# A change to a kernel

A Trainium2 kernel in raw Bass. Each change is traced through the code before it is run; then its result is given, and at the end why.

## The inputs

From the reference program:

~~~python
D_MODEL = 1024
BATCH = 1
SEQ = 512
DEPTH = 4
N_MIXERS = 3
N_A_LAYERS = (DEPTH + 2) // 3
N_B_LAYERS = (DEPTH + 1) // 3
N_C_LAYERS = DEPTH // 3
HEAD_DIM = 64
EPS = 1e-6
A_GROUPS = ((128, 1), (512, 4), (2048, 16))
A_N_GROUPS = len(A_GROUPS)
A_HEADS = 8
A_BLOCK = 128
A_IN = 3 * A_N_GROUPS * A_HEADS * HEAD_DIM
A_OUT = A_HEADS * HEAD_DIM
B_HEADS = 16
B_KV_HEADS = 4
B_IDX_HEADS = 8
B_IDX_DIM = 64
B_TOPK_MAX = 256
B_BLOCK = 128
B_SPLITS = (B_HEADS * HEAD_DIM, B_KV_HEADS * HEAD_DIM, B_KV_HEADS * HEAD_DIM,
            B_IDX_HEADS * B_IDX_DIM, B_IDX_DIM, B_IDX_HEADS)
B_IN = sum(B_SPLITS)
B_OUT = B_HEADS * HEAD_DIM
C_HEADS = 8
C_KDIM = 128
C_VDIM = 128
C_CONV = 4
C_CHUNK = 64
C_CONV_CH = 2 * C_HEADS * C_KDIM + C_HEADS * C_VDIM
C_SPLITS = (C_CONV_CH, C_HEADS * C_VDIM, C_HEADS, C_HEADS)
C_IN = sum(C_SPLITS)
C_OUT = C_HEADS * C_VDIM
D_FF = 4 * D_MODEL
NUM_BUCKETS = 32
MAX_DISTANCE = 2048
A_BIAS_COLS = A_N_GROUPS * A_HEADS
def setup_inputs(seed: int = 0) -> dict:
    key = jax.random.key(seed)
    ks = jax.random.split(key, 21)
    def nrm(k, shape, scale):
        return jax.random.normal(k, shape, jnp.float32) * scale
    def gain(k, shape):
        return 1.0 + 0.05 * jax.random.normal(k, shape, jnp.float32)
    dt = jnp.exp(jax.random.uniform(ks[20], (N_C_LAYERS, C_HEADS), jnp.float32, math.log(1e-3), math.log(1e-1)))
    return {
        'x': nrm(ks[0], (BATCH, SEQ, D_MODEL), 1.0),
        'rel_bias': nrm(ks[1], (NUM_BUCKETS, N_BIAS_COLS), 0.5),
        'norm_mix': gain(ks[2], (DEPTH, D_MODEL)),
        'norm_mlp': gain(ks[3], (DEPTH, D_MODEL)),
        'mlp_w1': nrm(ks[4], (DEPTH, D_MODEL, D_FF), D_MODEL ** -0.5),
        'mlp_w2': nrm(ks[5], (DEPTH, D_FF, D_MODEL), D_FF ** -0.5),
        'a_w_in': nrm(ks[6], (N_A_LAYERS, D_MODEL, A_IN), D_MODEL ** -0.5),
        'a_q_gain': gain(ks[7], (N_A_LAYERS, HEAD_DIM)),
        'a_k_gain': gain(ks[8], (N_A_LAYERS, HEAD_DIM)),
        'a_w_out': nrm(ks[9], (N_A_LAYERS, A_OUT, D_MODEL), A_OUT ** -0.5),
        'b_w_in': nrm(ks[10], (N_B_LAYERS, D_MODEL, B_IN), D_MODEL ** -0.5),
        'b_q_gain': gain(ks[11], (N_B_LAYERS, HEAD_DIM)),
        'b_k_gain': gain(ks[12], (N_B_LAYERS, HEAD_DIM)),
        'b_w_out': nrm(ks[13], (N_B_LAYERS, B_OUT, D_MODEL), B_OUT ** -0.5),
        'c_w_in': nrm(ks[14], (N_C_LAYERS, D_MODEL, C_IN), D_MODEL ** -0.5),
        'c_conv_w': nrm(ks[15], (N_C_LAYERS, C_CONV, C_CONV_CH), C_CONV ** -0.5),
        'c_a_log': jnp.log(jax.random.uniform(ks[16], (N_C_LAYERS, C_HEADS), jnp.float32, 1.0, 16.0)),
        'c_dt_bias': jnp.log(jnp.expm1(dt)),
        'c_o_gain': gain(ks[17], (N_C_LAYERS, C_VDIM)),
        'c_w_out': nrm(ks[18], (N_C_LAYERS, C_OUT, D_MODEL), C_OUT ** -0.5),
    }
def setup_inputs(seed=0):
    import zlib
    import numpy as np
    out = dict(_drawn_inputs(seed))
    spreads = {}
    factors = {'a_q_gain': 4.203, 'a_k_gain': 4.045, 'b_q_gain': 8.0, 'b_k_gain': 8.0, 'c_o_gain': 3.905}
    for name, (base, spread) in spreads.items():
        noise = np.random.default_rng([zlib.crc32(name.encode()), seed]).standard_normal(out[name].shape)
        drawn = base * np.exp(spread * noise) if base else spread * noise
        out[name] = __import__('jax').numpy.asarray(drawn.astype(out[name].dtype))
    for name, factor in factors.items():
        out[name] = (out[name] * factor).astype(out[name].dtype)
    return out
~~~

## The kernel

This version passes the check below. Parts that the changes do not touch are left out, as marked.

~~~python
import math
from contextlib import ExitStack
import concourse.bass as bass
import numpy as np
from concourse import mybir
F32 = mybir.dt.float32
F32R = mybir.dt.float32r
ALU = mybir.AluOpType
ACT = mybir.ActivationFunctionType
AX = mybir.AxisListType
P = 128
TOK = 512
NB = TOK // P
DM = 1024
# ... lines 15 to 18 left out
CW = 256
EPS = 1e-6
HD = 64
A_HEADS, A_GROUPS = 8, ((128, 1), (512, 4), (2048, 16))
A_PAIRS = A_HEADS // 2
B_HEADS, B_KV, B_IDX = 16, 4, 8
# ... lines 25 to 27 left out
BIAS_COLS = len(A_GROUPS) * A_HEADS + B_HEADS
# ... lines 29 to 42 left out
B_EARLY = (21, 8)
# ... lines 44 to 78 left out
def trunk(nc, x_in, rel_bias, params, c_gates, masks, bucket_rows, bias_mask, mlp_w1, mlp_w2,
          a_w_in, a_w_out, b_w_in, b_w_out, c_w_in, c_w_out, out, layers=range(DEPTH)):
    CHUNKS = [c for c in plan() if c[1] in layers]
# ... lines 82 to 94 left out
    with ExitStack() as ctx:
        def sb(name, shape, dt=F32):
            return ctx.enter_context(nc.sbuf_tensor(name, shape, dt))
        def sem(name):
            return ctx.enter_context(nc.semaphore(name))
# ... lines 100 to 113 left out
        arena = sb("arena", [P, ARENA])
# ... lines 115 to 130 left out
        bank = [ctx.enter_context(nc.psum_tensor(f"bank{k}", [P, TOK], F32)) for k in range(8)]
# ... lines 132 to 143 left out
        copied = sem("copied")
        qsq_raw, ki_ready, gate_z = sem("qsq_raw"), sem("ki_ready"), sem("gate_z")
# ... lines 146 to 151 left out
        pt_done, pt_copied, pv_done = sem("pt_done"), [sem(f"pt_copied{s}") for s in range(2)], sem("pv_done")
        rinv_done, rinv_spread, rinv_copied = sem("rinv_done"), sem("rinv_spread"), sem("rinv_copied")
        y_done = sem("y_done")
# ... lines 155 to 160 stand in the diff
        as_done, al_done, ap_done, ar_done = sem("as_done"), sem("al_done"), sem("ap_done"), sem("ar_done")
        an_done, at_turned, at_copied = sem("an_done"), sem("at_turned"), sem("at_copied")
        apv_done, ao_done = sem("apv_done"), sem("ao_done")
# ... lines 164 to 187 left out
        q_first, copy_first, at_q, at_c = {}, {}, 0, 0
        for i in layers:
            q_first[i], copy_first[i] = at_q, at_c
# ... lines 191 to 193 left out
        for n, c in enumerate(CHUNKS):
            stage, i = c[:2]
            li = list(layers).index(i)
            for j in range(tile0[n + 1] - tile0[n]):
# ... lines 198 to 200 left out
                elif stage in ("ao", "bo"):
                    evac.append((x_added, added(li, False) + (tile0[n + 1] - tile0[n]) * c[2] + j + 1))
                elif stage == "mlp":
                    q, k = divmod(k, 16)
                    evac.append((None, None) if k < 8 else (x_added, added(li, True) + 8 * q + k - 8 + 1))
                elif stage in ("aqk", "bq", "bk"):
# ... lines 207 to 229 left out
        bw = part(NB * B_IDX).rearrange("p (b n) -> p b n", b=NB)
        score = {b: part(P * (b + 1)) for b in (1, 2, 3)}
# ... lines 232 to 236 left out
        bqi = [part(TOK) for _ in range(4)]
        bki = part(TOK)
        bw_row = part(TOK)
        brelu = [bpt[k // 2][:, k % 2, :] for k in range(6)]
# ... lines 241 to 263 left out
        m_decay, m_last = cmask[:, 0, :], cmask[:, 1, :]
        m_level = [cmask[:, 2 + k, :] for k in range(LEVELS)]
        gz, ge, gu, gl_, gd, gr = (m.rearrange("p c n -> p (c n)")[0:C_HEADS, :] for m in (*atl, Tm, Um, Wm))
        def by_block(m):
# ... lines 268 to 276 stand in the diff
        def flat(m):
            return m.rearrange("p c n -> p (c n)")
        def bk4(k):
            return bank[k][:].rearrange("p (c n) -> p c n", c=NB)
# ... lines 281 to 298 left out
        def b_fill(s):
            first, share = B_EARLY
            return max(0, share * (s - first)), max(0, min(96, share * (s - first + 1)))
        def b_ended(i, s):
            lo, hi = b_fill(s)
            tiles = [(n, t) for n in (chunk_at["bo", i, 0], chunk_at["bo", i, 1]) for t in range(tile0[n], tile0[n + 1])]
            return [x for k, x in enumerate(tiles) if lo < 12 * k + 12 <= hi]
# ... lines 306 to 423 left out
        def _(pool):
            def split(n, value=None):
# ... lines 426 to 428 left out
                for c in range(0, CT, 2):
                    k = slice(c, c + 2)
                    ins = nc.gpsimd.tensor_tensor(w_lo[s][:, k, :], raw[s][:, k, :], w_hi[s][:, k, :].bitcast(F32),
                                                  ALU.subtract)
                ins.then_inc(w_lo_done, 1)
# ... lines 434 to 436 left out
            def qk_scale(kind, Q, dst):
                pool.wait_ge(qrs_done, Q + 1)
                nc.gpsimd.tensor_tensor(dst, dst, mem[kind]["rs"], ALU.mult).then_inc(qk_ready, 1)
            def mixer_a(i):
                U0, Q = first_a[i], q_first[i]
                def weights_scaled(u):
                    pool.wait_ge(ar_done, U0 + u + 1)
                    for half in range(2):
                        t = al[u % 4][:, half, 0:P * a_blocks(u)]
                        c = 2 * (u % A_PAIR_UNITS) + half
                        nc.gpsimd.tensor_scalar(t, t, a_stat(u // A_PAIR_UNITS, 2)[:, c:c + 1], None,
                                                ALU.mult).then_inc(an_done, 1)
# ... lines 449 to 469 left out
            def mixer_b(i):
                n0, Q = first_chunk["bkw", i], q_first[i]
                def masked(u):
                    f, z, b = b_unit(u)
                    t, n = b_masked(u), P * (b + 1)
                    pool.wait_ge(bbias_loaded[f % 2], 32 * (f // 2 + 1))
                    pool.wait_ge(mask_ready, 4 - b)
                    if t >= 2:
# ... lines 478 to 492 stand in the diff
                for u in range(B_UNITS):
                    f, z, b = b_unit(u)
                    if b:
# ... lines 496 to 503 left out
            def mixer_c(i):
# ... lines 505 to 507 left out
                for h in range(C_HEADS):
                    pool.wait_ge(at_done, h + 1)
                    for k in range(1, LEVELS):
                        if k > 3:
                            pool.wait_ge(w_done, 6 * h + k - 3)
                        nc.gpsimd.tensor_tensor(atl[k % 3], at, m_level[k].unsqueeze(1).to_broadcast([P, NB, P]),
                                                ALU.mult).then_inc(atl_done, 1)
# ... lines 515 to 521 left out
            for i in layers:
# ... lines 523 to 525 left out
                elif KINDS[i] == 1:
# ... lines 527 to 538 left out
        def _(act):
            def rounding(n, raw_v=None, lin_v=None):
# ... lines 541 to 546 left out
                nc.scalar.activation(w_hi[s][:], raw[s][:], ACT.Copy).then_inc(w_hi_done, 1)
# ... lines 548 to 550 left out
            def prepare(m, c, x0):
                act.wait_ge(x_added, x0 + c + 1)
                gain = norm_gain(m) + c
                nc.scalar.activation(h_hi[:, c, :], x[:, c, :], ACT.Copy, scale=par[:, gain:gain + 1]).then_inc(hh_done, 1)
# ... lines 555 to 557 left out
            def norm(m, kind):
                act.wait_ge(norm_sum, m + 1)
                attention = kind in (0, 1)
                if attention:
                    nc.scalar.activation(em, stat_bank[:], ACT.Identity, bias=eps2_col[:], scale=EPS / DM)
                    cols = rs_col[:, 0:2 * NB if kind == 0 else NB]
                    ins = nc.scalar.activation(cols, bank[6][:, 0:2 * NB if kind == 0 else NB], ACT.Ln,
                                               bias=eps_col[:], scale=1.0 / DM)
                if kind != 0:
                    ins = nc.scalar.activation(rs, stat_bank[:], ACT.Ln, bias=eps_col[:], scale=1.0 / DM)
                ins.then_inc(ln_done, 1)
                act.wait_ge(ln_done, m + 1)
                if attention:
                    ins = nc.scalar.activation(cols, cols, ACT.Exp, scale=-0.5)
                if kind != 0:
                    ins = nc.scalar.activation(rs, rs, ACT.Exp, scale=-0.5)
                ins.then_inc(rs_done, 1)
# ... lines 575 to 582 left out
            def hidden(j, g):
# ... lines 584 to 588 left out
                nc.scalar.activation(g_hi[:, j, :], gsq[j % 2], ACT.Copy).then_inc(gh_done, 1)
# ... lines 590 to 611 left out
            def copy_tile(t, dst, src, **kw):
                act.wait_ge(lin_done, t + 1)
                nc.scalar.activation(dst, src, ACT.Copy, **kw).then_inc(copied, 1)
# ... lines 615 to 618 left out
            def qk_tile(kind, t, Q, dst, gain, query):
# ... lines 620 to 629 left out
                nc.scalar.activation(blocks(dst), src, ACT.Copy, scale=par[:, gain:gain + 1]).then_inc(q_evac, 1)
            def values(t, c, dst, far=False):
                act.wait_ge(lin_done, t + 1)
                for z in range(2):
                    b = 2 * (t % 2) + z
                    r = b + (NB if far else 0)
                    ins = nc.scalar.activation(dst[:, b, c:c + CW], lin_bank[t % 2][:, CW * z:CW * z + CW], ACT.Copy,
                                               scale=rs_col[:, r:r + 1])
                ins.then_inc(copied, 1)
            def qk_rms(kind, Q):
# ... lines 640 to 643 left out
                nc.scalar.activation(r, stat_bank[:], ACT.Ln, scale=1.0 / HD).then_inc(qln_done, 1)
                act.wait_ge(qln_done, Q + 1)
                nc.scalar.activation(r, r, ACT.Exp, scale=-0.5).then_inc(qrs_done, 1)
# ... lines 647 to 654 left out
            def mixer_a(li, i):
# ... lines 656 to 697 left out
                for s in range(A_UNITS + 6):
# ... lines 699 to 705 left out
                    if z == 2 and f:
                        act.wait_ge(aclamp_done, F0 + f)
                        nc.scalar.activation(asg, adl, ACT.Exp, scale=-1.0).then_inc(aexp_done, 1)
                    part(2 * s)
                    if 2 <= s < A_UNITS + 2 and s - 2 >= 3 * A_PAIR_UNITS:
# ... lines 711 to 713 left out
                        nc.scalar.activation(apt[u % 3], bank[4 + u % 2][:], ACT.Copy).then_inc(at_copied, 1)
                    part(2 * s + 1)
                    if z == 4 and f:
                        act.wait_ge(ay_done, F0 + f)
                        nc.scalar.activation(g_hi[:, f - 1, :], o_near[(f - 1) % 2], ACT.Copy).then_inc(yh_done, 1)
            def mixer_b(li, i):
                n0, Q = first_chunk["bkw", i], q_first[i]
                t0 = tile0[n0]
                def load_bias(f):
                    if f >= 2:
                        act.wait_ge(l_done, 8 * (f - 1))
                    for half in range(2):
                        row = 3 * A_HEADS + 8 * (f // 4) + f % 4 + 4 * half
                        src = bass.AP(bias_dram.tensor, row * RW, [[1, P], [1, TOK]])
# ... lines 728 to 738 stand in the diff
                        act.wait_ge(l_done, 2 * u + half + 1)
                        t = bl[u % 4][:, half, 0:P * (b + 1)]
                        c = 2 * b + half
                        nc.scalar.activation(t, t, ACT.Exp, bias=b_stat(f, 0)[:, c:c + 1], scale=-1.0,
                                             accum_out=b_stat(f, 1)[:, c:c + 1]).then_inc(p_done, 1)
                def copy_turned(u):
# ... lines 745 to 748 left out
                    nc.scalar.activation(bpt[u % 3][:, 0, 0:n], bank[4][:, 0:n], ACT.Copy).then_inc(pt_copied[0], 1)
# ... lines 750 to 752 left out
                copy_tile(t0, bki, lin_bank[t0 % 2][:])
                copy_tile(t0 + 1, by_block(bw_row[0:B_IDX, :]), reversed_blocks(lin_bank[1][0:B_IDX, :]),
                          scale=float(B_IDX) ** -0.5)
# ... lines 756 to 761 stand in the diff
                        act.wait_ge(iw_turned, 1)
                        nc.scalar.activation(bw.rearrange("p b n -> p (b n)"), bank[4][:, 0:NB * B_IDX],
                                             ACT.Copy).then_inc(iw_ready, 1)
                dst = bk + bq
                for k in range(12):
                    t = t0 + 6 + k
                    for z in range(4):
                        if (k, z) in INDEX_AT:
                            for p in (INDEX_AT[k, z], INDEX_AT[k, z] + 1):
                                index_relu(p)
# ... lines 772 to 780 left out
                for s in range(B_UNITS + 6):
# ... lines 782 to 788 left out
                    if z == 2 and f:
                        act.wait_ge(rinv_spread, f)
                        act.wait_ge(y_done, f - 1) if f > 1 else act.wait_ge(qk_ready, Q + 10)
                        nc.scalar.activation(brs, stat_bank[:], ACT.Copy).then_inc(rinv_copied, 1)
                    if z == 3 and f:
                        act.wait_ge(y_done, f)
                        nc.scalar.activation(g_hi[:, f - 1, :], byf, ACT.Copy).then_inc(yh_done, 1)
# ... lines 796 to 798 left out
            def c_tanh(i, items):
                for h, k in items:
# ... lines 801 to 806 left out
                    else:
                        act.wait_ge(copied, copy_first[i] + 2 + 4 * h + 4)
                        src = cg[h % 2]
                    nc.scalar.activation(cth[n % 2], src, ACT.Tanh).then_inc(tanh_done, 1)
            def mixer_c(li, i):
# ... lines 812 to 817 left out
                act.wait_ge(copied, copy_first[i] + 1)
                nc.scalar.activation(beta_row[C8, :], beta_row[C8, :], ACT.Tanh, scale=0.5).then_inc(gate_exp, 1)
# ... lines 820 to 823 left out
                nc.scalar.activation(ge, ge, ACT.Exp, scale=-1.0).then_inc(gate_exp, 1)
# ... lines 825 to 829 left out
                nc.scalar.activation(flat(gc_col), bank[2][:, 0:32], ACT.Copy).then_inc(cols_copied, 1)
                nc.scalar.activation(flat(beta_col), bank[3][:, 0:32], ACT.Copy).then_inc(cols_copied, 1)
# ... lines 832 to 849 left out
                def norms(h):
                    for k in range(2):
                        act.wait_ge(cln_done, 2 * h + k + 1)
                        nc.scalar.activation(crs[k], crs[k], ACT.Exp, scale=-0.5).then_inc(crs_done, 1)
# ... lines 854 to 857 left out
                for h in range(C_HEADS):
# ... lines 859 to 864 left out
                    nc.scalar.activation(Tm, bk4(2), ACT.Copy).then_inc(t_init, 1)
                    for k in range(1, LEVELS):
                        act.wait_ge(w_done, 6 * h + k)
                        nc.scalar.activation(Wm, bk4(3), ACT.Copy).then_inc(w_copied, 1)
# ... lines 869 to 873 left out
                    nc.scalar.activation(wt, bk4(4), ACT.Copy, scale=-1.0).then_inc(wt_copied, 1)
                    for c in range(NB):
                        act.wait_ge(vn_done, 4 * h + c + 1)
                        nc.scalar.activation(vn[c % 2], bk4(5)[:, c, :], ACT.Copy).then_inc(vn_copied, 1)
# ... lines 878 to 890 left out
                    nc.scalar.activation(ors, bank[3][:], ACT.Ln, bias=eps_col[:], scale=1.0 / P).then_inc(oln_done, 1)
                    act.wait_ge(oln_done, h + 1)
                    nc.scalar.activation(ors, ors, ACT.Exp, scale=-0.5).then_inc(ors_done, 1)
                    act.wait_ge(y32_done, h + 1)
                    nc.scalar.activation(g_hi[:, h, :], on, ACT.Copy).then_inc(yh_done, 1)
# ... lines 896 to 903 left out
            nc.scalar.activation(par[:, G_AQ:G_AQ + 2], par[:, G_AQ:G_AQ + 2], ACT.Copy, scale=-HD ** -0.5).then_inc(scaled, 1)
            nc.scalar.activation(par[:, G_BQ:G_BQ + 1], par[:, G_BQ:G_BQ + 1], ACT.Copy, scale=-HD ** -0.5).then_inc(scaled, 1)
            nc.scalar.activation(par[:, G_CONV:NPARAM], par[:, G_CONV:NPARAM], ACT.Copy, scale=0.5).then_inc(scaled, 1)
# ... lines 907 to 922 left out
        def _(dve):
            def sum_square(m, c):
# ... lines 925 to 929 left out
                nc.vector.tensor_tensor(ss, sq[0] if c == 1 else ss, sq[c % 2], ALU.add).then_inc(ss_added, 1)
            def low_x(m, c):
                gain = norm_gain(m) + c
                dve.wait_ge(hh_done, 8 * m + c + 1)
                nc.vector.scalar_tensor_tensor(h_lo[:, c, :], x[:, c, :], par[:, gain:gain + 1],
                                               h_hi[:, c, :].bitcast(F32), ALU.mult, ALU.subtract).then_inc(hl_done, 1)
            def residual(t0, x0, m):
                for c in range(CT + 1):
                    if c < CT:
                        dve.wait_ge(lin_done, t0 + c + 1)
                        nc.vector.tensor_tensor(x[:, c, :], x[:, c, :], lin_bank[(t0 + c) % 2][:],
                                                ALU.add).then_inc(x_added, 1)
# ... lines 942 to 945 left out
            def hidden(t, g):
                for j in range(8):
# ... lines 948 to 950 left out
                    nc.vector.scalar_tensor_tensor(relu_t[j % 2], lin_bank[j % 2][:], 0.0, rs, ALU.max,
                                                   ALU.mult).then_inc(relu_done, 1)
# ... lines 953 to 955 left out
            def mlp(li, i, m):
                T, G, X = tile0[first_chunk["mlp", i]], 8 * QUARTERS * li, added(li, True)
                dve.wait_ge(rs_done, 2 * li + 2)
                with dve.Fori(0, QUARTERS - 1) as q:
# ... lines 960 to 962 left out
                    for c in range(CT):
                        dve.wait_ge(lin_done, t[8 + c + 1])
                        nc.vector.tensor_tensor(x[:, c, :], x[:, c, :], lin_bank[c % 2][:], ALU.add).then_inc(x_added, 1)
# ... lines 966 to 969 left out
            def add_eps(kind, Q, query):
# ... lines 971 to 980 left out
                nc.vector.tensor_tensor(blocks(sq_), blocks(sq_), e, ALU.add).then_inc(qsq_done, 1)
            def mixer_a(li, i):
# ... lines 983 to 1020 left out
                def mixed(f):
# ... lines 1022 to 1025 left out
                    nc.vector.tensor_scalar(asg, asg, 1.0, None, ALU.add).then_inc(amix_step, 1)
# ... lines 1027 to 1029 left out
                    nc.vector.tensor_tensor(near, near, asg, ALU.mult).then_inc(amix_step, 1)
                    dve.wait_ge(amix_step, M + 4)
                    nc.vector.tensor_tensor(near, near, far, ALU.add).then_inc(ay_done, 1)
# ... lines 1033 to 1036 left out
                def part(G):
                    for stage, k, n, t in a_ended(i, G):
# ... lines 1039 to 1041 left out
                        elif stage == "ao":
                            dve.wait_ge(lin_done, t + 1)
                            nc.vector.tensor_tensor(x[:, j, :], x[:, j, :], lin_bank[j % 2][:], ALU.add).then_inc(x_added, 1)
# ... lines 1045 to 1069 left out
                        clamped(f - 1)
                    if z == 4 and f:
                        low(f - 1)
            def mixer_b(li, i):
# ... lines 1074 to 1094 stand in the diff
                    for _ in rounds:
                        dve.wait_ge(topk_step, step[0])
                        nc.vector.max(best, score[b]).then_inc(topk_step, 1)
                        dve.wait_ge(topk_step, step[0] + 1)
                        nc.vector.match_replace(out=score[b], in_to_replace=best, in_values=score[b],
                                                imm_value=TAKEN).then_inc(topk_step, 1)
                        step[0] += 2
                    if ROUNDS - 1 in rounds:
                        dve.wait_ge(topk_step, step[0])
                        nc.vector.tensor_scalar(score[b], score[b], TAKEN / 1.5, -MASKED, ALU.is_gt,
                                                ALU.mult).then_inc(mask_ready, 1)
                def logits(u):
# ... lines 1107 to 1115 left out
                    for half in range(2):
                        bias = btm[b_masked(u) % 2][:, half, 0:n] if b else bbias[f % 2][:, half, TOK - n:TOK]
                        c = 2 * b + half
                        nc.vector.tensor_tensor_reduce(
                            out=bl[u % 4][:, half, 0:n], in0=bank[2 + half][:, 0:n], in1=bias, scale=1.0,
                            scalar=-TAKEN, op0=ALU.add, op1=ALU.min,
# ... lines 1122 to 1131 left out
                def outputs(f):
                    dve.wait_ge(pv_done, 4 * f + 4)
                    dve.wait_ge(rinv_copied, f + 1)
                    nc.vector.tensor_tensor(by_block(byf), reversed_blocks(bank[6][:]), reversed_blocks(brs),
                                            ALU.mult).then_inc(y_done, 1)
# ... lines 1137 to 1157 stand in the diff
                        outputs(f - 1)
                    if s < B_UNITS:
                        logits(s)
                    if 2 <= s < B_UNITS + 2:
# ... lines 1162 to 1166 left out
                    for n, t in b_ended(i, s):
                        j = t - tile0[chunk_at["bo", i, 0]]
                        dve.wait_ge(lin_done, t + 1)
                        nc.vector.tensor_tensor(x[:, j, :], x[:, j, :], lin_bank[t % 2][:], ALU.add).then_inc(x_added, 1)
            def c_copy(i, h, k):
                dve.wait_ge(lin_done, tile0[first_chunk["chd", i]] + 4 * h + k + 1)
                b = lin_bank[k % 2][:]
                if k < 3:
# ... lines 1175 to 1177 left out
                    nc.vector.tensor_tensor(cx[t % 2], b, rs, ALU.mult).then_inc(copied, 1)
                else:
                    nc.vector.scalar_tensor_tensor(cg[h % 2], b, 0.5, rs, ALU.mult, ALU.mult).then_inc(copied, 1)
            def conv_steps(i, h, k, steps):
                t = 3 * h + k
                y, xt = cy[h % 2][k], cx[t % 2]
                for s in steps:
                    w = par[:, G_CONV + (3 - s) * 3 * C_HEADS + k * C_HEADS + h:][:, 0:1]
                    if s == 0:
                        dve.wait_ge(copied, copy_first[i] + 2 + 4 * h + k + 1)
                        nc.vector.tensor_scalar(y, xt, w, None, ALU.mult).then_inc(conv_step, 1)
                    else:
                        dve.wait_ge(conv_step, 3 * t + s)
                        nc.vector.scalar_tensor_tensor(y[:, s:], xt[:, :TOK - s], w, y[:, s:], ALU.mult,
                                                       ALU.add).then_inc(conv_step if s < 3 else conv_done, 1)
            def silu(h, k):
# ... lines 1194 to 1196 left out
                nc.vector.scalar_tensor_tensor(y, cth[n % 2], 1.0, y, ALU.add, ALU.mult).then_inc(silu_done, 1)
            def c_gates_steps(i):
                step = [0]
                C8 = slice(0, C_HEADS)
                def link(ins):
                    step[0] += 1
                    ins.then_inc(gate_step, 1)
                    dve.wait_ge(gate_step, step[0])
                dve.wait_ge(lin_done, tile0[first_chunk["cab", i]] + 1)
                nc.vector.tensor_tensor(beta_row[C8, :], lin_bank[0][C8, :], rs[C8, :], ALU.mult).then_inc(copied, 1)
                dve.wait_ge(lin_done, tile0[first_chunk["cab", i]] + 2)
                nc.vector.tensor_tensor(gz, lin_bank[1][C8, :], rs[C8, :], ALU.mult).then_inc(copied, 1)
                dve.wait_ge(copied, copy_first[i] + 2)
                dve.wait_ge(cmask_loaded, 32)
                nc.vector.tensor_scalar(gz, gz, gate_in[C8, 1:2], None, ALU.add).then_inc(gate_z, 1)
# ... lines 1212 to 1215 left out
                nc.vector.tensor_scalar(gu, ge, 1.0, None, ALU.add).then_inc(gate_ln, 1)
# ... lines 1217 to 1228 left out
                for c in range(NB):
                    ins = nc.vector.tensor_tensor_scan(gc_row[C8, P * c:P * c + P], ones[C8, :], gr[:, P * c:P * c + P],
                                                       0.0, ALU.mult, ALU.add)
                ins.then_inc(gates_ready, 1)
            def mixer_c(li, i):
# ... lines 1234 to 1250 left out
                def normed(h):
                    dve.wait_ge(crs_done, 2 * h + 2)
                    nc.vector.scalar_tensor_tensor(flat(qn), cy[h % 2][0], float(P) ** -0.5, crs[0], ALU.mult, ALU.mult)
                    nc.vector.tensor_tensor(flat(kn), cy[h % 2][1], crs[1], ALU.mult).then_inc(qkn_done, 1)
                def keys_scaled(h):
# ... lines 1256 to 1260 left out
                    nc.vector.tensor_tensor(k_dec, bk4(4), spread(k_decay, h), ALU.mult).then_inc(kv_scaled, 1)
                def spread(col, h):
                    return col[:, :, h:h + 1].to_broadcast([P, NB, P])
                beside = {1: ((0, (0, 1, 2)),), 2: ((1, None), (0, (3,))), 3: ((1, (0, 1)),), 4: ((1, (2, 3)),),
# ... lines 1265 to 1267 left out
                for h in range(C_HEADS):
                    nxt = h + 1 < C_HEADS
                    dve.wait_ge(grow_done, h + 1)
                    for c in range(NB):
                        ins = nc.vector.scalar_tensor_tensor(decay[:, c, :], bk4(2)[:, c, :], gc_col[:, c, h:h + 1],
                                                             m_decay, ALU.subtract, ALU.add)
                    ins.then_inc(age_done, 1)
# ... lines 1275 to 1278 left out
                    nc.vector.tensor_tensor(at, bk4(6), decay, ALU.mult).then_inc(at_raw, 1)
                    dve.wait_ge(at_raw, h + 1)
                    nc.vector.tensor_tensor(at, at, bk4(3), ALU.mult).then_inc(at_done, 1)
                    dve.wait_ge(at_done, h + 1)
                    nc.vector.tensor_tensor(Um, at, m_level[0].unsqueeze(1).to_broadcast([P, NB, P]),
                                            ALU.mult).then_inc(level0_done, 1)
# ... lines 1285 to 1287 left out
                    nc.vector.tensor_tensor(qkd, bk4(7), decay, ALU.mult).then_inc(qkd_done, 1)
# ... lines 1289 to 1331 left out
            for k in range(3):
                a, z = TOK * k, min(RW, TOK * k + TOK)
                ins = nc.vector.tensor_tensor(bias_rows[0:BIAS_COLS, a:z], bank[(2, 3, 6)[k]][0:BIAS_COLS, 0:z - a],
# ... lines 1335 to 1357 left out
        def _(pe):
            def product(n, t, acts, kt, lo, hi, act_sem, act0, tok):
# ... lines 1360 to 1364 left out
                if tok is None or tok == "wide":
                    cols = slice(P * j, P * j + P)
                    first = 0 if tok is None else kt * (P * (tile0[n + 1] - tile0[n]) * CHUNKS[n][2] // DM)
# ... lines 1368 to 1384 left out
                lo, hi = lo * len(steps) // 24, hi * len(steps) // 24
# ... lines 1386 to 1410 left out
            def out_proj(li, i):
# ... lines 1412 to 1424 left out
                for k in range(4):
                    for j in range(2):
                        lo = 24 * (kt - 1) // kt if k == 0 else 0
# ... lines 1428 to 1469 left out
            def mixer_a(li, i):
                U0, F0, Q, Y = first_a[i], first_pair[i], q_first[i], y_first[i]
                def tile(stage, k, n, t, lo, hi, act_sem=None):
# ... lines 1473 to 1476 left out
                    else:
                        product(n, t, H, CT, lo, hi, act_sem, 16 * li, None)
                def fill(G):
                    f, z = divmod(G, 2 * A_PAIR_UNITS)
                    if f < A_PAIRS:
                        tiles = a_tiles(i, f)
                        lo, hi = (24 * len(tiles) * v // 16 for v in (z, z + 1))
# ... lines 1484 to 1524 left out
                def weigh(u):
                    f, z = divmod(u, A_PAIR_UNITS)
                    nb = a_blocks(u)
                    if u in (0, A_UNITS // 2):
                        pe.wait_ge(copied, copy_first[i] + (6 if u == 0 else 12))
                    pe.wait_ge(at_copied, U0 + u + 1)
                    if U0 + u:
                        pe.wait_ge(ao_done, U0 + u)
                    for k in range(nb):
                        b, g = (z + 1 - nb + k, 0) if a_near(u) else (z - NB, 1 + k)
                        for half in range(2):
                            c = (g * A_HEADS + 2 * f + half) * HD
                            p = P * (nb * half + k)
                            mm = nc.tensor.matmul(bank[6][HD * half:HD * half + HD, 0:P], av[:, b, c:c + HD],
                                                  apt[u % 3][:, p:p + P], start=k == 0, stop=k == nb - 1)
                    mm.then_inc(apv_done, 1)
                def difference(f):
# ... lines 1542 to 1544 left out
                    for z in range(A_PAIR_UNITS):
                        for half in range(2):
                            rows = stat_bank[HD * half:HD * half + HD, :]
                            out = rows[:, P * z:P * z + P] if z < NB else by_class(rows)[:, z - NB, :]
                            c = 2 * z + half
                            mm = nc.tensor.matmul(out, lse[:, c:c + 1].to_broadcast([P, HD]), ident[:, ::-1], start=z == 0,
# ... lines 1551 to 1553 left out
                for k in range(6):
                    n = chunk_at["aqk", i, k // 2]
                    t = tile0[n] + k % 2
                    if k == 0:
                        tile("aqk", 0, n, t, 0, 24, hl_done)
                        norm(2 * li, "classes")
                        continue
# ... lines 1561 to 1569 left out
                for s in range(A_UNITS + 4):
                    f, z = divmod(s, A_PAIR_UNITS)
                    if 3 <= s < A_UNITS + 3:
                        weigh(s - 3)
# ... lines 1574 to 1577 left out
                    fill(2 * s)
                    fill(2 * s + 1)
                    if z == 1 and f:
                        difference(f - 1)
# ... lines 1582 to 1592 stand in the diff
                            mm = nc.tensor.transpose(bank[4][:, B_IDX * b:B_IDX * b + B_IDX],
# ... lines 1594 to 1610 stand in the diff
                sum_qk(1, Q + 9)
                pe.wait_ge(qk_ready, Q + 10)
                pe.wait_ge(idx_relu, 24)
                def scores(u):
# ... lines 1615 to 1617 left out
                    for half in range(2):
                        r = slice(HD * half, HD * half + HD)
# ... lines 1620 to 1622 left out
                def turn(u):
                    b = b_unit(u)[2]
                    for half in range(2):
# ... lines 1626 to 1628 left out
                        for k in range(b + 1):
                            c = slice(P * k, P * k + P)
                            mm = nc.tensor.transpose(bank[4 + half][:, c], bl[u % 4][:, half, c], ident)
                        mm.then_inc(pt_done, 1)
                def weigh(u):
                    f, z, b = b_unit(u)
                    if u == 0:
                        pe.wait_ge(copied, copy_first[i] + 8)
                    if z == 0 and f:
                        pe.wait_ge(y_done, f)
                    for half in range(2):
                        pe.wait_ge(pt_copied[half], u + 1)
                    for k in range(b + 1):
                        for half in range(2):
                            c = (2 * (f // 4) + half) * HD
                            mm = nc.tensor.matmul(bank[6][HD * half:HD * half + HD, P * b:P * b + P], bv[:, k, c:c + HD],
                                                  bpt[u % 3][:, half, P * k:P * k + P], start=k == 0, stop=k == b)
                    mm.then_inc(pv_done, 1)
                def spread_inverses(f):
                    pe.wait_ge(rinv_done, f + 1)
                    pe.wait_ge(rinv_copied, f) if f else pe.wait_ge(qln_done, Q + 10)
                    for b in range(NB):
                        for half in range(2):
                            c = 2 * b + half
                            mm = nc.tensor.matmul(stat_bank[HD * half:HD * half + HD, P * b:P * b + P],
                                                  b_stat(f, 2)[:, c:c + 1].to_broadcast([P, HD]), ident, start=True, stop=True)
                    mm.then_inc(rinv_spread, 1)
                def fill(s):
                    lo, hi = b_fill(s)
                    for k in range(8):
                        a, z = max(lo, 12 * k), min(hi, 12 * k + 12)
                        if a < z:
                            n = chunk_at["bo", i, k // 4]
                            product(n, tile0[n] + k % 4, (g_hi, g_lo), 4, 2 * (a - 12 * k), 2 * (z - 12 * k), yl_done,
                                    y_first[i], "wide")
                    if s in (B_UNITS + 1, B_UNITS + 2):
                        n = chunk_at["bo", i, 2]
# ... lines 1666 to 1679 stand in the diff
                C8 = slice(0, C_HEADS)
                product(n0, tile0[n0], H, CT, 0, 24, hl_done, 16 * li, None)
                norm(2 * li)
                product(n0, tile0[n0] + 1, H, CT, 0, 24, None, 0, None)
                def fill(h, lo, hi):
                    if h == C_HEADS:
                        for j in range(2):
                            a, z = (min(max(v - 48 * j, 0), 48) * 21 // 48 for v in (lo, hi))
                            if a < z:
                                out_ahead(i, j, a, z)
                    else:
                        for k in range(4):
                            a, z = max(lo, 24 * k), min(hi, 24 * k + 24)
# ... lines 1693 to 1890 left out
~~~

## The check

Each version is built for the chip and then run in the instruction-level simulator with its race detector on. The run must end, and the outputs must be finite and agree with the reference within bounds. A version can fail by a data race, a semaphore race, a deadlock, NaN or inf, wrong values, a read of memory that it has not written, or a refusal by the build. The simulator fills memory that was never written with NaN and refuses most reads of bytes that still belong to an earlier tile.

## Change 1, to the kernel above

~~~diff
--- before.py
+++ after.py
@@ -155,6 +155,7 @@
         yh_done, yl_done = sem("yh_done"), sem("yl_done")
         iw_turned, iw_ready = sem("iw_turned"), sem("iw_ready")
         idx_done, idx_relu, idx_acc = sem("idx_done"), sem("idx_relu"), sem("idx_acc")
+        idx_low, idx_raw = sem("idx_low"), sem("idx_raw")
         topk_step, mask_ready, tm_done = sem("topk_step"), sem("mask_ready"), sem("tm_done")
         scaled = sem("scaled")
         out_turned, out_copied, out_saved = sem("out_turned"), sem("out_copied"), sem("out_saved")
@@ -268,9 +269,9 @@
             return m.rearrange("p (b n) -> p b n", b=NB)
         def reversed_blocks(m):
             return by_block(m)[:, :, ::-1]
-        INDEX_AT = {(0, z): 2 * z for z in range(4)}
-        INDEX_AT.update({(2 + z // 2, 2 * (z % 2)): 8 + 2 * z for z in range(4)})
-        INDEX_AT.update({(6 + z // 2, 2 * (z % 2)): 16 + 2 * z for z in range(4)})
+        INDEX_AT = {(0, 1): 6}
+        INDEX_AT.update({(1 + z // 2, 2 * (z % 2)): 8 + 2 * z for z in range(4)})
+        INDEX_AT.update({(4 + z // 2, 2 * (z % 2)): 16 + 2 * z for z in range(4)})
         ROUNDS = TOPK // 8
         def norm_gain(m):
             return (G_MIX if m % 2 == 0 else G_MLP) + CT * layers[m // 2]
@@ -478,15 +479,31 @@
                         pool.wait_ge(l_done, 2 * (4 * ((t - 2) // 3) + (0, 2, 3)[(t - 2) % 3] + 1))
                     nc.gpsimd.tensor_tensor(btm[t % 2][:, :, 0:n], bbias[f % 2][:, :, TOK - n:TOK],
                                             score[b].unsqueeze(1).to_broadcast([P, 2, n]), ALU.add).then_inc(tm_done, 1)
+                def low_sums(pieces):
+                    for p in pieces:
+                        b, hd = 3 - p // 8, p % 8
+                        n = P * (b + 1)
+                        pool.wait_ge(idx_relu, p + 1)
+                        r = brelu[p % 6][:, 0:n]
+                        if hd == 0:
+                            continue
+                        if hd > 1:
+                            pool.wait_ge(idx_low, p - 9 - (b == 1))
+                        other = brelu[(p - 1) % 6][:, 0:n] if hd == 1 else score[b]
+                        nc.gpsimd.tensor_tensor(score[b], other, r, ALU.add).then_inc(idx_low, 1)
                 pool.wait_ge(copied, copy_first[i] + 1)
                 pool.wait_ge(rs_done, 2 * list(layers).index(i) + 1)
                 nc.gpsimd.tensor_tensor(bki, bki, rs, ALU.mult).then_inc(ki_ready, 1)
                 for k in range(4):
                     split_ahead(n0 + k)
+                pool.wait_ge(iw_ready, 1)
+                low_sums(range(8, 16))
                 dst = bk + bq
                 for k in range(10):
                     if k:
                         qk_scale(1, Q + k - 1, dst[k - 1])
+                    if k == 2:
+                        low_sums(range(16, 24))
                     if k % 2:
                         split_ahead(n0 + 4 + k // 2)
                 qk_scale(1, Q + 9, dst[9])
@@ -728,11 +745,18 @@
                         nc.scalar.dma_start(bbias[f % 2][:, half, :], src).then_inc(bbias_loaded[f % 2], 16)
                 def index_relu(p):
                     act.wait_ge(idx_done, p + 1)
-                    if p >= 6:
+                    if p >= 14:
+                        act.wait_ge(idx_low, max(1, p - 14 - (p >= 22)))
+                    elif p >= 6:
                         act.wait_ge(idx_acc, p - 5)
-                    n = P * (3 - p // 8 + 1)
-                    nc.scalar.activation(brelu[p % 6][:, 0:n], bank[2 + p % 2][:, 0:n], ACT.Relu,
-                                         scale=HD ** -0.5).then_inc(idx_relu, 1)
+                    b, hd = 3 - p // 8, p % 8
+                    r = brelu[p % 6][:, 0:P * (b + 1)]
+                    ins = nc.scalar.activation(r, bank[2 + p % 2][:, 0:P * (b + 1)], ACT.Relu, scale=HD ** -0.5)
+                    if b < 3:
+                        ins.then_inc(idx_raw, 1)
+                        act.wait_ge(idx_raw, p - 7)
+                        ins = nc.scalar.activation(r, r, ACT.Copy, scale=bw[:, b, hd:hd + 1])
+                    ins.then_inc(idx_relu, 1)
                 def probs(u):
                     f, z, b = b_unit(u)
                     for half in range(2):
@@ -756,6 +780,9 @@
                 round_ahead(n0)
                 for k in range(4):
                     copy_tile(t0 + 2 + k, by_block(bqi[k]), reversed_blocks(lin_bank[k % 2][:]))
+                    if k:
+                        index_relu(2 * k - 2)
+                        index_relu(2 * k - 1)
                     if k % 2:
                         round_ahead(n0 + 1 + k // 2)
                     if k == 0:
@@ -1074,21 +1101,19 @@
                 Q, step = q_first[i], [0]
                 dve.wait_ge(rs_done, 2 * li + 1)
                 dve.wait_ge(iw_ready, 1)
-                def index_sums(pieces):
-                    for p in pieces:
-                        b, hd = 3 - p // 8, p % 8
-                        n = P * (b + 1)
-                        dve.wait_ge(idx_relu, p + 1)
-                        w = bw[:, b, hd:hd + 1]
+                def index_sums():
+                    for hd in range(B_IDX):
+                        dve.wait_ge(idx_relu, hd + 1)
+                        w = bw[:, 3, hd:hd + 1]
                         if hd == 0:
-                            nc.vector.tensor_scalar(score[b], brelu[p % 6][:, 0:n], w, None, ALU.mult).then_inc(idx_acc, 1)
+                            nc.vector.tensor_scalar(score[3], brelu[0], w, None, ALU.mult).then_inc(idx_acc, 1)
                         else:
-                            dve.wait_ge(idx_acc, p)
-                            nc.vector.scalar_tensor_tensor(score[b], brelu[p % 6][:, 0:n], w, score[b], ALU.mult,
+                            dve.wait_ge(idx_acc, hd)
+                            nc.vector.scalar_tensor_tensor(score[3], brelu[hd % 6], w, score[3], ALU.mult,
                                                            ALU.add).then_inc(idx_acc, 1)
                 def top(b, rounds):
                     if 0 in rounds:
-                        dve.wait_ge(idx_acc, 8 * (4 - b))
+                        dve.wait_ge(idx_acc, 8) if b == 3 else dve.wait_ge(idx_low, 7 * (3 - b))
                         nc.vector.tensor_tensor(score[b][:, P * b:P * b + P], score[b][:, P * b:P * b + P], causal,
                                                 ALU.add).then_inc(topk_step, 1)
                         step[0] += 1
@@ -1137,21 +1162,14 @@
                 def low(f):
                     dve.wait_ge(yh_done, y_first[i] + f + 1)
                     nc.vector.tensor_tensor(g_lo[:, f, :], byf, g_hi[:, f, :].bitcast(F32), ALU.subtract).then_inc(yl_done, 1)
-                index_sums(range(8))
-                beside = {2: ((3, 0, 7),), 3: ((3, 7, 11),), 4: ((3, 11, 15),), 5: ((3, 15, 16),), 6: ((2, 0, 5),),
-                          7: ((2, 5, 10),), 8: ((2, 10, 14),), 9: ((2, 14, 16), (1, 0, 1)), 10: ((1, 1, 6),),
-                          11: ((1, 6, 11),)}
+                index_sums()
+                beside = {2: ((3, 0, 13),), 3: ((3, 13, 16),), 4: ((2, 0, 5),), 5: ((2, 5, 10),), 6: ((2, 10, 15),),
+                          7: ((2, 15, 16), (1, 0, 5)), 8: ((1, 5, 11),), 9: ((1, 11, 16),)}
                 for k in range(2, 12):
-                    for b, lo, hi in beside[k]:
-                        if (b, lo) == (1, 0):
-                            index_sums(range(20, 24))
+                    for b, lo, hi in beside.get(k, ()):
                         for r in range(lo, hi):
                             top(b, (r,))
-                    if k in (2, 5, 7):
-                        p = {2: 8, 5: 12, 7: 16}[k]
-                        index_sums(range(p, p + 4))
                     add_eps(1, Q + k - 2, k >= 4)
-                top(1, range(11, 16))
                 for s in range(B_UNITS + 6):
                     f, z = divmod(s, NB)
                     if z == 3 and f:
@@ -1582,11 +1600,23 @@
             def mixer_b(li, i):
                 n0, Q = first_chunk["bkw", i], q_first[i]
                 t0 = tile0[n0]
+                def index_scores(first):
+                    for p in (first, first + 1):
+                        b, hd = 3 - p // 8, p % 8
+                        if p >= 2:
+                            pe.wait_ge(idx_relu, p - 1)
+                        r = slice(HD * (hd % 2), HD * (hd % 2) + HD)
+                        nc.tensor.matmul(bank[2 + p % 2][:, 0:P * (b + 1)], bqi[hd // 2][r, P * b:P * b + P],
+                                         bki[r, 0:P * (b + 1)], start=True, stop=True).then_inc(idx_done, 1)
                 product(n0, t0, H, CT, 0, 24, hl_done, 16 * li, None)
                 norm(2 * li, True)
                 product(n0, t0 + 1, H, CT, 0, 24, None, 0, None)
                 for k in range(4):
                     product(n0 + 1 + k // 2, t0 + 2 + k, H, CT, 0, 24, None, 0, None)
+                    if k:
+                        pe.wait_ge(copied, copy_first[i] + 2 + k)
+                        pe.wait_ge(ki_ready, 1)
+                        index_scores(2 * k - 2)
                     if k == 0:
                         pe.wait_ge(copied, copy_first[i] + 2)
                         for b in range(NB):
@@ -1594,17 +1624,11 @@
                                                      bw_row[0:B_IDX, P * b:P * b + P], ident[0:B_IDX, 0:B_IDX])
                         mm.then_inc(iw_turned, 1)
                 pe.wait_ge(copied, copy_first[i] + 6)
-                pe.wait_ge(ki_ready, 1)
                 for k in range(12):
                     t, n = t0 + 6 + k, n0 + 3 + k // 2
                     for z in range(4):
-                        for p in (INDEX_AT[k, z], INDEX_AT[k, z] + 1) if (k, z) in INDEX_AT else ():
-                            b, hd = 3 - p // 8, p % 8
-                            if p >= 2:
-                                pe.wait_ge(idx_relu, p - 1)
-                            r = slice(HD * (hd % 2), HD * (hd % 2) + HD)
-                            nc.tensor.matmul(bank[2 + p % 2][:, 0:P * (b + 1)], bqi[hd // 2][r, P * b:P * b + P],
-                                             bki[r, 0:P * (b + 1)], start=True, stop=True).then_inc(idx_done, 1)
+                        if (k, z) in INDEX_AT:
+                            index_scores(INDEX_AT[k, z])
                         if z == 2 and k >= 3:
                             sum_qk(1, Q + k - 3)
                         product(n, t, H, CT, 6 * z, 6 * z + 6, None, 0, "pair" if k < 2 else None)
@@ -1666,14 +1690,14 @@
                         product(n, tile0[n] + s - B_UNITS - 1, (g_hi, g_lo), 4, 0, 18, yl_done, y_first[i], "wide")
                 for s in range(B_UNITS + 3):
                     f, z = divmod(s, NB)
-                    if s >= 3:
-                        weigh(s - 3)
                     if s < B_UNITS:
                         scores(s)
                     if 2 <= s < B_UNITS + 2:
                         turn(s - 2)
                     if z == 1 and f:
                         spread_inverses(f - 1)
+                    if s >= 3:
+                        weigh(s - 3)
                     fill(s)
             def mixer_c(li, i):
                 n0, n1 = first_chunk["cab", i], first_chunk["chd", i]
~~~

### Trace

1. Hunks in order.
 - New semaphores `idx_low`, `idx_raw`.
 - `INDEX_AT`: piece 6 at (0,1); 8, 10, 12, 14 at (1,0), (1,2), (2,0), (2,2); 16, 18, 20, 22 at (4,0), (4,2), (5,0), (5,2).
 - Pool: `low_sums` adds pieces 8..23 into `score[2]` and `score[1]`, with 8..15 before its k loop and 16..23 at k == 2.
 - ACT: `index_relu` gets new slot waits and a second activation scaled by `bw`; pieces 0..5 move beside the `bqi` copies.
 - DVE: `index_sums` keeps only block 3; `top` waits on `idx_low`; `beside` is reshaped.
 - PE: `index_scores` moves earlier; `weigh(s - 3)` moves after scores, turn and spread.

2. Early scores. PE at k=1 waits for `copied` at first+3, meaning bki, bw_row and `bqi[0]` are copied, then issues pieces 0 and 1, which read `bqi[0]`. At k=3 it waits for first+5 and pieces 4 and 5 read `bqi[2]`. Pieces 6 and 7 come after the first+6 wait and read `bqi[3]`. `ki_ready` is waited before piece 0, so the scaled bki is covered. Bank reuse: piece p waits `idx_relu` at p-1, which is piece p-2 finished. For b < 3 that increment now sits on the second activation, later than the bank read, so the bank is free.

3. Scaled copy on ACT. For p=8, `idx_raw` becomes 1 and the wait is p-7 = 1; for p=23 it is 16 of 16. The in-place second activation is therefore ordered behind the first. `bw` was written by ACT itself, so is that read ordered? Piece 6 waits `idx_acc` at 1, which DVE raises only after `dve.wait_ge(iw_ready, 1)`. Piece 8 follows it on ACT, which settles the read of bw. A per-partition scale AP on Copy is the form already used with `par`.

4. Pool counts. `idx_low` is raised by every piece except hd == 0. Piece 9 raises it to 1, piece 15 to 7, piece 17 to 8, piece 23 to 14. Own-chain waits: p=10 waits 10-9 = 1, p=15 waits 6, p=18 waits 18-9-1 = 8, p=23 waits 13. Each equals the preceding add. Piece 9 reads `brelu[2]` and `brelu[3]`, holding pieces 8 and 9. Piece 17 reads `brelu[4]` and `brelu[5]`, holding pieces 16 and 17. Both operands are SBUF, legal for Pool. `top(2)` waits 7 and `top(1)` waits 14, both full totals.

5. Slot reuse in `index_relu`: piece p overwrites `brelu[p % 6]`, last holding piece p-6.
 - p=6 waits `idx_acc` 1 and p=13 waits 8: pieces 0 and 7 consumed.
 - p=14: the old piece is 8, read by piece 9's add, count 1. The wait is max(1, 0) = 1.
 - p=15: old piece 9, count 1, wait 1.
 - p=16: old piece 10, count 2, wait 2. p=21: old piece 15, count 7, wait 7.
 - p=22: old piece 16, slot 4. Piece 16 takes `continue`, so its only reader is piece 17's add, whose completion makes the count 8. The wait is 22-14-1 = 7.
 - p=23: old piece 17, count 8, wait 23-14-1 = 8.
 So p=22 is one short: a count of 7 says only that block 2's sum has ended.

6. Does something else order piece 17's add before the slot-4 write? ACT's other wait is `idx_done` 23. PE issues piece 22 after `idx_relu` 21, raised by ACT alone. Earlier Pool work reaching ACT: Pool runs `low_sums(range(16, 24))` after `qk_scale(1, Q + 1, ...)` and before `qk_scale(1, Q + 2, ...)`. PE at k=5, z=2 issues piece 22 ahead of `sum_qk(1, Q + 2)`, so ACT cannot have passed a norm of Q+2 by then. A reuse wait on the shared rs for Q+1 would need only scale Q+0, which precedes the low sums. The weight split Pool performs at k=3 comes after `low_sums`; the split at k=1 and those ahead of the loop come before it, so tiles 4 and 5 need not depend on piece 17. DVE's first dependence on the block 1 sum is `top(1, (0,))` at k=7. The interiors of `qk_tile` and `split_ahead` are not printed, but no printed line carries piece 17's completion back to ACT.

7. Effect: ACT's Relu for piece 22 may write 256 columns of `brelu[4]` while Pool still reads piece 16 there. Engines are unsynchronized apart from semaphores, as the Trainium skill's overview, "Trainium Architecture — The Big Picture", says, so the likely lead of Pool is not an order.

8. Deadlock check. Pool's first `low_sums` needs piece 15 at PE tile 2. Chunks through n0+3 have had `split_ahead` called, and the old order already held Pool at k=1 until tile 3's sum. Pieces 20 and 21 wait `idx_low` 6 and 7, available from block 2. Pool at k=2 waits for piece 23 at tile 5, before the sum of Q+2 that its own k=3 needs. No cycle shows.

9. DVE rounds: block 3 has 0..16, block 2 has 0..5, 5..10, 10..15, 15..16, and block 1 has 0..5, 5..11, 11..16. All 16 rounds occur once each, in block order, so `mask_ready` still reaches 1, 2, 3.

10. PE reorder. At s=7, scores and turn precede `weigh(4)`. `weigh(4)` needs `y_done` 1, from `outputs(0)` at DVE s=7, needing pv_done 4 from `weigh(3)` at PE s=6. Turning unit s-2 needs the copy of unit s-3, whose slot was last read by unit s-6, weighed three steps before. `spread_inverses` keeps its own `rinv_copied` wait. The move holds together.

11. Weighing: the missing order at p=22 is the only fault found. The values would probably be right in the usual timing, but the write-after-read on `brelu[4]` has no edge, and a detector that follows semaphores should report it. Forecast: a data race between ACT piece 22 and Pool piece 17.

Verdict before the run: it fails with a data race (chance of passing: 8 in 100).

### Result

The version failed with a data race.

~~~text
RaceCondition: Single-core race (core 0)
WRITE(arena) without proper synchronization with prior op READ(arena) which is Pool instruction #342, but this WRITE is only synchronized with Pool instructions through #336.
Prior Instruction I-997 :  PL TensorTensor wait:S[idx_relu]>=18 out=[dt.float32@arena_set+15392:[[20840, 128], [1, 256]]] in=[dt.float32@arena_set+10240:[[20840, 128], [1, 256]], dt.float32@arena_set+10752:[[20840, 128], [1, 256]]] op=AluOpType.add  update:S[idx_low]++1
Current Instruction I-2873 : ACT Activation wait:S[idx_low]>=7 out=[dt.float32@arena_set+10240:[[20840, 128], [1, 256]]] in=[dt.float32@bank2_set:[[512, 128], [1, 256]], 0, 0.125, 0] func=ActivationFunctionType.Relu  update:S[idx_raw]++1
~~~

## Trying a fix

Step 5 found it. I-2873 is piece 22's Relu, released at `idx_low` 7 and overwriting offset 10240, `brelu[4]`; I-997 is piece 17's add, Pool #342, which reads it. The `(p >= 22)` correction must start at 23, so that piece 22 waits for 8.

~~~diff
--- before.py
+++ after.py
@@ -747,5 +747,5 @@
                     act.wait_ge(idx_done, p + 1)
                     if p >= 14:
-                        act.wait_ge(idx_low, max(1, p - 14 - (p >= 22)))
+                        act.wait_ge(idx_low, max(1, p - 14 - (p >= 23)))
                     elif p >= 6:
                         act.wait_ge(idx_acc, p - 5)
~~~

Piece 22 now waits for 8, which piece 17's add raises; pieces 14 to 21 and 23 keep their counts. Piece 23 follows directly on ACT and already waited for 8, and piece 17 does not depend on piece 22, so no new cycle arises. The remaining risk is a second race hidden by the first, around the moved scores, `bpt` reuse or the reordered `weigh`, in lines partly left out. Chance of passing: 88 in 100.

The patched version passed the check.

The pass confirms that a count of 8 for piece 22 closes the race and that no second fault stops this run; the patched version was not run on a chip. The patch cures the fault and adds no order beyond what the slot needs, since `p` ends at 23 and only piece 22's count changes. It gives up ACT's chance to fill that slot before piece 17's add ends. The own-chain waits in `low_sums` need no like repair.

## Why change 1 failed

The rule that decides the case is that a slot's last reader on another engine must have completed before the overwrite, and some chain of waits must carry that completion to the writer. Here the only wait that could carry it is the one on `idx_low`, so it must ask for at least the count that this reader leaves. It follows from the code's counts and the message. Before the change every piece raised `idx_acc`, so the single wait `p - 5` always covered the sum that read piece p - 6.

On a chip the order is also missing: the Trainium skill's overview has the engines running in parallel, ordered only by semaphores, and calls unsynced access a real hazard. Wrong block 1 scores are possible if Pool lags; that is not run.

The trace in hindsight. The forecast was right, by the cause that the message reports. Step 5 decided it, and its counts hold. Step 6 rested partly on unprinted interiors, `qk_tile` and `split_ahead`; the message closes that doubt, since ACT's order with Pool stopped short of the add. Step 11's "probably" about the values in the failing version stays open, as its run stopped at the race. The patched version's pass bears out steps 8 and 10 in the simulator, on the added Pool waits and the moved `weigh(s - 3)`, since it keeps both.

To carry over. When a slot-reuse wait counts a semaphore that some pieces skip, tabulate for each overwrite which later instruction last reads the old piece and the count after it. Do this first for the piece whose own step adds nothing and is read by its successor.
